# A change to a kernel

A Trainium2 kernel in Tile. Each change is traced through the code before it is run; then its result is given, and at the end why.

## The inputs

From the reference program:

~~~python
D_MODEL = 1024
BATCH = 1
SEQ = 512
DEPTH = 1
DEC_BATCH = 1
DEC_SEQ = 256
PAST_LEN = 128
N_META = 16
NORM_EPS = 1e-6
SSM_WIDTH = D_MODEL // 2
SSM_GROUP = 16
SSM_GROUPS = SSM_WIDTH // SSM_GROUP
SSM_STATE = 64
SSM_DT_MIN = 1e-3
SSM_DT_MAX = 1e-1
RET_HEADS = 4
RET_QK_DIM = 128
RET_V_DIM = 2 * RET_QK_DIM
RET_QK_WIDTH = RET_HEADS * RET_QK_DIM
RET_V_WIDTH = RET_HEADS * RET_V_DIM
RET_CHUNK = 128
ROPE_BASE = 10000.0
D_FF = ((-(-8 * D_MODEL // 3) + 255) // 256) * 256
IN_SPLITS = (SSM_WIDTH, RET_QK_WIDTH, RET_QK_WIDTH, RET_V_WIDTH, RET_V_WIDTH, D_MODEL, D_MODEL)
IN_WIDTH = sum(IN_SPLITS)
IN_SPLIT_POINTS = tuple(sum(IN_SPLITS[:i + 1]) for i in range(len(IN_SPLITS) - 1))
kernel_name = "hybrid_s5_retention_encoder"
_drawn_inputs = setup_inputs
def setup_inputs(seed: int = 0) -> dict:
    key = jax.random.key(seed)
    ks = jax.random.split(key, 24)
    f32 = jnp.float32
    def normal(k, shape):
        return jax.random.normal(k, shape, f32)
    def dense(k, fan_in, fan_out):
        return normal(k, (DEPTH, fan_in, fan_out)) * fan_in ** -0.5
    def gain(k, shape):
        return 1.0 + 0.02 * normal(k, shape)
    ssm_shape = (DEPTH, 2, SSM_GROUPS, SSM_STATE)
    b_shape = (DEPTH, 2, SSM_GROUPS, SSM_STATE, SSM_GROUP)
    c_shape = (DEPTH, 2, SSM_GROUPS, SSM_GROUP, SSM_STATE)
    n_idx = jnp.arange(SSM_STATE, dtype=f32)
    heads = jnp.arange(RET_HEADS, dtype=f32)
    decay_init = jnp.log(2.0 ** (5.0 + heads) - 1.0)
    return {
        "x_prompt": normal(ks[0], (BATCH, SEQ, D_MODEL)),
        "x_sample": normal(ks[1], (DEC_BATCH, DEC_SEQ, D_MODEL)),
        "meta_tokens": 0.5 * normal(ks[2], (N_META, D_MODEL)),
        "norm_mix_g": gain(ks[3], (DEPTH, D_MODEL)),
        "w_in": dense(ks[4], D_MODEL, IN_WIDTH),
        "ssm_lam_re": -0.5 + 0.01 * normal(ks[5], ssm_shape),
        "ssm_lam_im": jnp.pi * n_idx + 0.01 * normal(ks[6], ssm_shape),
        "ssm_log_step": jax.random.uniform(ks[7], (DEPTH, 2, SSM_GROUPS), f32,
                                           math.log(SSM_DT_MIN), math.log(SSM_DT_MAX)),
        "ssm_b_re": normal(ks[8], b_shape) * (2 * SSM_GROUP) ** -0.5,
        "ssm_b_im": normal(ks[9], b_shape) * (2 * SSM_GROUP) ** -0.5,
        "ssm_c_re": 0.5 * normal(ks[10], c_shape),
        "ssm_c_im": 0.5 * normal(ks[11], c_shape),
        "ssm_d": normal(ks[12], (DEPTH, SSM_WIDTH)),
        "w_ssm_glu": dense(ks[13], SSM_WIDTH, 2 * D_MODEL),
        "ret_decay_logit": decay_init + 0.01 * normal(ks[14], (DEPTH, 2, RET_HEADS)),
        "w_ret_out": dense(ks[15], RET_V_WIDTH, D_MODEL),
        "w_out": dense(ks[16], D_MODEL, D_MODEL),
        "norm_ffn_g": gain(ks[17], (DEPTH, D_MODEL)),
        "w_ffn_in": dense(ks[18], D_MODEL, 2 * D_FF),
        "w_ffn_out": dense(ks[19], D_FF, D_MODEL),
        "norm_final_g": gain(ks[20], (D_MODEL,)),
    }
def setup_inputs(seed=0):
    import zlib
    import numpy as np
    out = dict(_drawn_inputs(seed))
    spreads = {}
    factors = {'norm_mix_g': 3.965, 'ssm_lam_re': 8.0, 'norm_ffn_g': 4.087, 'norm_final_g': 2.958}
    for name, (base, spread) in spreads.items():
        noise = np.random.default_rng([zlib.crc32(name.encode()), seed]).standard_normal(out[name].shape)
        drawn = base * np.exp(spread * noise) if base else spread * noise
        out[name] = jnp.asarray(drawn.astype(out[name].dtype))
    for name, factor in factors.items():
        out[name] = (out[name] * factor).astype(out[name].dtype)
    return out
~~~

## The kernel

This version passes the check below. Parts that the changes do not touch are left out, as marked.

~~~python
import math
from collections import deque
import concourse.bass as bass
import concourse.tile as tile
from concourse import mybir
from concourse.masks import make_identity
F32 = mybir.dt.float32
F32R = mybir.dt.float32r
I32 = mybir.dt.int32
AF = mybir.ActivationFunctionType
ALU = mybir.AluOpType
PSUM = bass.MemoryType.PSUM
DRAM = bass.MemoryType.DRAM
D = 1024
NM = 16
SP = 512
SS = 256
NT = SP + SS
NA = NT + NM
KT = D // 128
H = 4
DV = 256
G = 32
DFF = 2816
KF = DFF // 128
EPS = 1e-6
MAGIC = 12582912.0
QSCALE = 128 ** -0.5
SPILL = 10
WR = 3
WH = 6
EARLY = (1, 2)
AH = 6
# ... lines 34 to 46 stand in the diff
    A = nc.scalar
    P = nc.gpsimd
    T = nc.tensor
    def pool(name, bufs=1, side=None, space=None):
        kw = {}
        if space is not None:
            kw["space"] = space
        if side is not None:
            kw["side"] = side
        if space is not DRAM:
            kw["reuse_waits"] = "tile"
        return tc.tile_pool(name=name, bufs=bufs, **kw)
    def raw(t):
        return t.bitcast(F32)
    def mm3(out, l, r, start, stop):
        T.matmul(out, l[0], r[0], start=start, stop=False)
        T.matmul(out, l[0], r[1], start=False, stop=False)
        T.matmul(out, l[1], r[0], start=False, stop=stop)
    def mm(out, l, r, start=True, stop=True):
        T.matmul(out, l, r, start=start, stop=stop)
    def tt(e, out, a, b, op):
        e.tensor_tensor(out=out, in0=a, in1=b, op=op)
    def ts(e, out, a, s1, op0, s2=None, op1=None):
        if op1 is None:
            e.tensor_scalar(out=out, in0=a, scalar1=s1, scalar2=None, op0=op0)
        else:
            e.tensor_scalar(out=out, in0=a, scalar1=s1, scalar2=s2, op0=op0, op1=op1)
    def stt(out, a, s, b, op0, op1):
        V.scalar_tensor_tensor(out=out, in0=a, scalar=s, in1=b, op0=op0, op1=op1)
    def act(out, a, f, **kw):
        A.activation(out=out, in_=a, func=f, **kw)
    MUL, ADD, SUB = ALU.mult, ALU.add, ALU.subtract
    ctx = []
    def enter(cm):
        p = cm.__enter__()
        ctx.append(cm)
# ... lines 83 to 91 left out
    kqscr = dr.tile([2 * H, 128, NA], F32, name="kqscr")
    vscr = dr.tile([H, 128, 6, DV], F32, name="vscr")
    vmscr = dr.tile([H, NM, DV], F32, name="vmscr")
    zscr = dr.tile([H, 128, 6, DV], F32, name="zscr")
    tabscr = dr.tile([H, 128, 6, 256], F32, name="tabscr")
    gascr = dr.tile([KT, 128, NT], F32, name="gascr")
    gbscr = dr.tile([KT, 128, NT], F32, name="gbscr")
# ... lines 99 to 113 left out
    wk = enter(pool("wk"))
    def load(src, p=None):
        if p is None:
            r = wk.tile([128, 1024], F32, name="wraw", tag="wraw", bufs=WR)
# ... lines 118 to 121 left out
    def convert(x, eng=V, p=wk, bufs=WH, tag="w"):
# ... lines 123 to 125 left out
        tt(eng, lo, x, raw(hi), SUB)
        return hi, lo
    def whole(src, **kw):
        box = []
        def first():
            box.append(load(src))
            return convert(box[0][:, 0:512], **kw)
        return [first, lambda: convert(box[0][:, 512:1024], **kw)]
    class Ops:
        def __init__(self, src, ahead):
            self.src, self.q, self.ahead = src, deque(), ahead
        def fill(self, n):
            while len(self.q) < n:
                f = next(self.src, None)
                if f is None:
                    return
                self.q.append(f())
        def next(self):
            self.fill(1)
            w = self.q.popleft()
            self.fill(self.ahead)
            return w
        def two(self):
            return [self.next(), self.next()]
    srcs = [I["win"][i] for i in range(44)] + [I["wro"][0], I["wro"][1]]
    for m in range(KT):
        srcs += ([I["wro"][m + 2]] if m + 2 < KT else []) + [I["wglu"][m]]
    raws = {}
    def fetch(*js):
        for j in js:
            if j < len(srcs) and j not in raws:
                raws[j] = load(srcs[j])
    def plain(j):
        def first():
            fetch(j, j + 1, j + 2)
# ... lines 161 to 169 left out
    def pair_unit(i):
# ... lines 171 to 174 left out
        def p1():
            fetch(j, j + 1, j + 2)
# ... lines 177 to 180 left out
        def p2():
            a11, a12, a21, a22 = pieces()
            tt(P, a11, a21, a11, SUB)
            return convert(a12)
        def p6():
            a11, a12, a21, a22 = pieces()
            w = convert(a11)
            tt(P, a12, a12, a11, SUB)
            tt(P, a11, a22, a11, SUB)
            return w
        def p4():
            w = convert(pieces()[3])
            fetch(j + 3)
            return w
        def p5():
            w = convert(pieces()[2])
            fetch(j + 4)
# ... lines 198 to 200 left out
    def wsl(w, off, n):
        return [x[:, off % 512:off % 512 + n] for x in w[off // 512]]
# ... lines 203 to 233 left out
    n1 = [n1p.tile([128, KT, NA], F32R, name=f"n1{s}") for s in ("hi", "lo")]
# ... lines 235 to 251 left out
    def tmp(n=G, dt=F32):
        nb[0] += 1
        return tp[-1].tile([128, n], dt, name=f"pt{nb[0]}", tag="pt", bufs=44 if tp[-1] is x0 else 12)
    def pexp(x, n):
# ... lines 256 to 263 left out
        stt(r, kf, -0.693359375, x, MUL, ADD)
        yield
        stt(r, kf, 2.12194440e-4, r, MUL, ADD)
# ... lines 267 to 269 left out
        for c in (1.0 / 720, 1.0 / 120, 1.0 / 24, 1.0 / 6, 0.5, 1.0):
            stt(p, p, c, r, ADD, MUL)
# ... lines 272 to 274 left out
        stt(x, p, 1.0, sc.bitcast(F32), ADD, MUL)
        yield
    def together(*gens):
        gens = list(gens)
        while gens:
            for g in list(gens):
                if next(g, gens) is gens:
# ... lines 282 to 289 left out
    def s5_params():
# ... lines 291 to 293 left out
        V.tensor_copy(out=dt, in_=prm[:, 2, :])
# ... lines 295 to 303 left out
        def angle():
# ... lines 305 to 308 left out
            yield from chain(
# ... lines 310 to 312 left out
                lambda: stt(r, kf, -c1, th, MUL, ADD),
                lambda: stt(r, kf, -c2, r, MUL, ADD),
                lambda: stt(r, kf, -c3, r, MUL, ADD),
# ... lines 316 to 318 left out
            def sine():
                ts(V, sn, zz, 1.0 / 362880, MUL)
                yield
                for c in (-1.0 / 5040, 1.0 / 120, -1.0 / 6):
                    stt(sn, sn, c, zz, ADD, MUL)
                    yield
                stt(sn, sn, 1.0, r, ADD, MUL)
                yield
            def cosine():
                ts(V, cs, zz, -1.0 / 3628800, MUL)
                yield
                for c in (1.0 / 40320, -1.0 / 720, 1.0 / 24, -0.5):
                    stt(cs, cs, c, zz, ADD, MUL)
# ... lines 332 to 335 left out
            for _ in range(2):
                s2, c2t = tmp(), tmp()
                yield from chain(
                    lambda: tt(V, c2t, sn, sn, MUL),
                    lambda: stt(s2, sn, 2.0, cs, MUL, MUL),
# ... lines 341 to 355 left out
        def powers():
            for st, n in ((1, 1), (2, 2), (4, 4)):
                ts_ = [x0.tile([128, 4, G], F32, name="pq", tag="pq", bufs=4)[:, :n] for _ in range(4)]
                ar = pw[:, 0, st:st + 1, :].to_broadcast([128, n, G])
                ai_ = pw[:, 1, st:st + 1, :].to_broadcast([128, n, G])
# ... lines 361 to 364 left out
                tt(V, pw[:, 0, st + 1:st + 1 + n, :], ts_[0], ts_[1], SUB)
                yield
                tt(V, pw[:, 1, st + 1:st + 1 + n, :], ts_[2], ts_[3], ADD)
                yield
        bts = [x0.tile([128, G, 16], F32, name="bt", tag="bt", bufs=2) for _ in range(2)]
        def inputs():
            t1, t2, t3, t4, cr, ci, nr = (tmp() for _ in range(7))
            ai = pw[:, 1, 1, :]
            yield from chain(
# ... lines 374 to 379 left out
                lambda: tt(V, t3, t3, t4, SUB),
# ... lines 381 to 387 left out
            tt(P, Bb[:, 0], Bb[:, 0], bts[0], SUB)
# ... lines 389 to 411 left out
    tp.append(x0)
    gmix = x0.tile([128, D], F32, name="gmix")
    braw = x0.tile([128, 2, G, 16], F32, name="braw")
    xts = [x0.tile([128, D], F32, name="xt", tag="xt", bufs=7) for _ in range(7)]
    nxs = [x0.tile([128, D], F32, name="nx", tag="nx", bufs=7) for _ in range(7)]
    rows = [128] * 6 + [NM]
    def load_x(i):
        src = I["meta"]
        if i < 6:
            src = I["xp"][128 * i:128 * i + 128] if i < 4 else I["xs"][128 * (i - 4):128 * (i - 4) + 128]
# ... lines 422 to 425 left out
    nc.sync.dma_start(out=prm, in_=I["s5p"])
    load_x(1)
    nc.sync.dma_start(out=gmix, in_=I["gmix"].to_broadcast([128, D]))
    load_x(2)
    fetch(0)
    load_x(3)
    fetch(1)
# ... lines 433 to 435 left out
    nc.sync.dma_start(out=braw, in_=I["s5b"])
    nc.sync.dma_start(out=Cc, in_=I["s5c"])
    nc.sync.dma_start(out=dcol[32:48], in_=I["s5d"])
    nc.sync.dma_start(out=eye[32:48], in_=I["eye"])
# ... lines 440 to 448 left out
    def scale_row(i):
        n = rows[i]
        stt(nxs[i][:n], xts[i][:n], rs[i][:, 0:1], gmix[:n], MUL, MUL)
    def n1_part(i, hf):
        return [x[:, hf * 4:hf * 4 + 4, 128 * i:128 * i + rows[i]] for x in n1]
    halves = {}
    def to_features(i):
        n = rows[i]
        halves[i] = []
        for hf in range(2):
# ... lines 459 to 462 left out
            halves[i].append(ps[:, :4 * n].rearrange("p (j c) -> p j c", j=4))
    def n1_hi(i):
        for hf, ps in enumerate(halves[i]):
            act(n1_part(i, hf)[0], ps, AF.Copy)
    def n1_lo(i):
        for hf, ps in enumerate(halves[i]):
            hi, lo = n1_part(i, hf)
            tt(V, lo, ps, raw(hi), SUB)
    def proj_block(ps, w, c0, width, kt=KT, act_src=n1, wofs=0, by_pass=False):
        if by_pass:
            for n, (i, j) in enumerate(((0, 0), (1, 0), (0, 1))):
                for k in range(kt):
                    mm(ps[:, :width], wsl(w, wofs + k * 128, 128)[i], act_src[j][:, k, c0:c0 + width],
                       n == 0 and k == 0, n == 2 and k == kt - 1)
            return
        for k in range(kt):
            mm3(ps[:, :width], wsl(w, wofs + k * 128, 128), [x[:, k, c0:c0 + width] for x in act_src],
                k == 0, k == kt - 1)
    def banks(ps):
        return [ps[:, 0], ps[:, 1]]
    def proj_fm(ps, w, meta=0, **kw):
        for b in range(2):
            proj_block(ps[:, b], w, 384 * b, 384 + meta * b, **kw)
    ups, uws = {}, {}
    def u_block(m, b):
        if b == 0:
            ups[m] = [single(), single()] if m == 2 else banks(pair())
        proj_block(ups[m][b], uws[m], 384 * b, 384 + NM * b, by_pass=m == 0 and b == 0)
# ... lines 491 to 502 left out
    def step(n):
        for _ in range(n):
            next(params, None)
# ... lines 506 to 555 left out
    BK = 4
    NB = G // BK
    def bank(b, pwt, t0, Bm, neg):
# ... lines 559 to 575 left out
        tt(P, er, er, tm, ADD if neg else SUB)
        tt(e2, ei, pr, bi, MUL)
        tt(e2, tn, pi, br, MUL)
        tt(e2, ei, ei, tn, SUB if neg else ADD)
        return er9, ei9
    def e_lane():
        def transposed(e):
            et = s5.tile([128, 2, BK, 128], F32, name="et", tag="et", bufs=2)
            for ri in range(2):
                ps = single()
                for g in range(BK):
                    T.transpose(ps[:, g * 128:(g + 1) * 128],
                                e[ri][:, g, 1:9].rearrange("p t h -> p (t h)"), ident)
                act(et[:, ri].rearrange("p g c -> p (g c)"), ps, AF.Copy)
            return et
        es = {0: bank(0, pwE, 0, Bb, False)}
        ets = {}
        yield
        es[1] = bank(1, pwE, 0, Bb, False)
        ets[0] = transposed(es[0])
        V.memset(X[64:128, :, :, 0:2], 0.0)
        V.memset(X[64:128, :, :, 66:67], 0.0)
        yield
        for b in range(NB):
            if b + 2 < NB:
# ... lines 601 to 606 stand in the diff
                psv = ps[:, :396].rearrange("p (g r c) -> p r g c", g=2, r=2)
                for gg in range(2):
                    g = g2 * 2 + gg
                    for ri in range(2):
                        mm(psv[:, ri, gg], et[:, ri, g, :], Vt[:, b * BK + g, :])
                gs = slice(b * BK + g2 * 2, b * BK + g2 * 2 + 2)
                act(X[0:64, :, gs, :], psv[0:64], AF.Copy)
                act(X[64:128, :, gs, 2:66], psv[64:128, :, :, 65:1:-1], AF.Copy)
                V.tensor_copy(out=X[64:128, :, gs, 67:99], in_=psv[64:128, :, :, 98:66:-1])
            if b == NB - 3:
                late_params()
            yield
    def scan_lane():
        Xf = X.rearrange("p r g c -> p (r g) c")
        A8f = A8.rearrange("p k r g -> p k (r g)")
        def step(dst, src, nseq, parts):
            pr = s5.tile([128, 2, 2, 64], F32, name="prod", tag="prod", bufs=1)
            pv = pr[:parts, :nseq]
            sh = [parts, nseq, 2, 64]
            def seqs(s0):
                a = Xf[:parts, :, s0:s0 + 65 * (nseq - 1) + 1:65] if nseq > 1 else Xf[:parts, :, s0:s0 + 1]
                return a.rearrange("p x s -> p s x")
            tt(V, pv, seqs(src)[:, :, None, :].to_broadcast(sh),
               A8f[:parts, None].to_broadcast(sh), MUL)
# ... lines 631 to 637 left out
        V.tensor_copy(out=X[0:64, :, :, 66:67], in_=X[0:64, :, :, 1:2])
# ... lines 639 to 642 left out
    def table_lane():
# ... lines 644 to 647 left out
        for b in range(NB + 2):
# ... lines 649 to 656 left out
            if b > 1:
                gs = slice((b - 2) * BK, (b - 1) * BK)
                ks = kss.pop(b - 2)
                k0 = ks[32:48, :, 0, :]
                tt(V, k0, k0, Dg[32:48, :, gs].rearrange("p h g -> p g h"), ADD)
                kd = kdscr[gs].rearrange("g h l k -> h g l k")
                nc.sync.dma_start(out=kd[:, :, 0:7], in_=ks[16:32, :, 2:9])
                nc.sync.dma_start(out=kd[:, :, 7:8], in_=ks[32:48, :, 0:1])
                nc.sync.dma_start(out=kd[:, :, 8:15], in_=ks[0:16, :, 1:8])
            if 0 < b < NB + 1:
# ... lines 667 to 669 left out
                ks = s5t.tile([48, BK, 9, 16], F32, name="ks", tag="ks", bufs=2)
                for g2 in range(BK // 2):
# ... lines 672 to 678 left out
                    act(ks[:, g2 * 2:g2 * 2 + 2].rearrange("p g j h -> p g (j h)"), psv, AF.Copy)
                kss[b - 1] = ks
# ... lines 681 to 740 left out
    def decay_params():
# ... lines 742 to 750 left out
        V.reciprocal(out=z, in_=z)
# ... lines 752 to 758 left out
        for c in (15, 13, 11, 9, 7, 5, 3):
            stt(s, s, 1.0 / c, zz, ADD, MUL)
# ... lines 761 to 763 left out
        stt(s, s, 1.0, z, ADD, MUL)
        yield
        stt(lgc, s, -2.0, l, MUL, ADD)
# ... lines 767 to 771 left out
        act(carry, lf, AF.Exp, scale=256.0)
        act(wm, lf[:16], AF.Exp, scale=midx[:, 0:1])
    def ret_tables():
        def rt():
            return s5.tile([128, 2, 256], F32, name="rt", tag="ys", bufs=2)
        for h in range(H):
            def dc(j):
                return dcols[:, j, h:h + 1]
            wq, wk_ = rt(), rt()
            act(wq[:, 0], jrow, AF.Exp, scale=dc(0), bias=dc(0))
            act(wq[:, 1], jrow, AF.Exp, scale=dc(4), bias=dc(5))
            yield
            act(wk_[:, 0], jrow, AF.Exp, scale=dc(1), bias=dc(2))
            act(wk_[:, 1], jrow, AF.Exp, scale=dc(3))
            nc.sync.dma_start(out=tabscr[h][:, 2:4], in_=wq)
# ... lines 787 to 789 left out
            dm, dt_ = rt(), rt()
            ts(V, dm, rel, 0.0, ALU.max, dc(0), MUL)
            yield
            ts(V, dt_, rel, 0.0, ALU.min, dc(4), MUL)
            tt(P, dm, dm, dt_, ADD)
            yield
            act(dm, dm, AF.Exp)
            yield
            nc.sync.dma_start(out=tabscr[h][:, 0:2], in_=dm)
# ... lines 799 to 804 left out
    def quarter(r, c):
        return [x[:, KH[r], TH[c]] for x in n1]
    B11, B21, T1, T2, B22, T3, T4 = range(7)
    nops = {B11: quarter(0, 0), B21: quarter(1, 0), B22: quarter(1, 1), T1: quarter(0, 1)}
    def rsum(out, op, c, eng):
        hi, lo = (raw(x[:, c]) for x in nops[op])
        tt(eng, out, hi, lo, ADD)
    def n1_split(op, c, x, eng=V):
        hi, lo = nops[op]
        act(hi[:, c], x, AF.Copy)
        tt(eng, lo[:, c], x, raw(hi[:, c]), SUB)
    def sums_lane():
        for c in range(4):
            b11, b12, b22 = (tc_.tile([128, 384], F32, name=n, tag=n) for n in ("b11", "b12", "b22"))
            rsum(b12, T1, c, P)
            rsum(b22, B22, c, P)
            tt(P, b22, b22, b12, SUB)
            rsum(b11, B11, c, P)
            yield
            n1_split(T3, c, b22)
            tt(P, b11, b11, b22, ADD)
            hi, lo = (raw(x[:, c]) for x in nops[B21])
            tt(P, b12, hi, b11, SUB)
            tt(P, b12, b12, lo, ADD)
            yield
            n1_split(T2, c, b11)
            n1_split(T4, c, b12)
            yield
    dlg = s5.tile([128, 8], F32, name="dlg")
    midx = s5.tile([16, 1], F32, name="midx")
    rel = s5.tile([128, 2, 256], F32, name="rel")
    jrow = s5.tile([128, 256], F32, name="jrow")
    tp.append(s5)
    lanes = {"e": e_lane(), "r": scan_lane(), "s": table_lane(), "y": y_lane(), "d": decay_lane()}
    clock = [0.0]
# ... lines 840 to 846 stand in the diff
        while events and events[0][0] <= clock[0] + 0.01:
            run_event(events.popleft()[1])
    cms = {}
    def run_event(name):
        nonlocal tn1, tc_
        if name == "free":
            for n in "es":
                for _ in lanes[n]:
                    pass
            leave(st_cm)
            leave(sp_cm)
            cms["tn"] = pool("tn1", side="right")
            tn1 = enter(cms["tn"])
            for op in (T4, T3, T2):
                nops[op] = [tn1.tile([128, 4, 384], F32R, name=f"n1t{op}{x}") for x in ("hi", "lo")]
            cms["tc"] = pool("tc", side="right")
            tc_ = enter(cms["tc"])
            lanes["c"] = sums_lane()
        else:
            next(lanes[name], None)
    tn1 = tc_ = None
    def stage():
        return s5.tile([128, NA], F32, name="sgst", tag="sgst", bufs=2)
    def kq_unit(i):
        meta = 0 if i % 2 else NM
        w = ws.two()
        ps = pair()
# ... lines 874 to 882 stand in the diff
        w = []
        for g in ((0, 1), (2, 3), (4, 5, 6)):
            pr = pair()
            ps = [pr[:, 0, :DV], pr[:, 1, :DV]] + ([single()[:NM, :DV]] if len(g) > 2 else [])
            for kh in range(2):
                if len(w) < 4:
                    w += ws.two()
                for p, j in zip(ps, g):
                    for k in range(4 * kh, 4 * kh + 4):
                        mm3(p, [x[:, k, 128 * j:128 * j + rows[j]] for x in n1], wsl(w, k * 256, 256),
                            k == 0, k == KT - 1)
                    yield HALF / 3
            s = stage()
            act(s[:, :512].rearrange("p (j c) -> p j c", j=2), pr[:, :, :DV], AF.Copy)
            nc.sync.dma_start(out=vscr[h][:, g[0]:g[0] + 2], in_=s[:, :512].rearrange("p (j c) -> p j c", j=2))
            if len(g) > 2:
                s = stage()
                act(s[:NM, :DV], ps[2], AF.Copy)
                nc.sync.dma_start(out=vmscr[h], in_=s[:NM, :DV])
    def plain_units():
        for i in range(2 * H):
            yield from kq_unit(i)
        for h in range(H):
            yield from v_unit(h)
    next(lanes["e"])
    u_block(0, 1)
    u_out(0)
    uws[3] = ws.two()
    u_block(1, 1)
    u_out(1)
    u_block(2, 1)
    u_out(2)
# ... lines 915 to 920 stand in the diff
    nc.sync.dma_start(out=rel, in_=I["rel"])
    nc.sync.dma_start(out=jrow, in_=I["jrow"])
    ws.ahead = WH - 2
    passed(0)
    for t in plain_units():
        passed(t)
    passed(1000)
    for g in lanes.values():
        for _ in g:
            pass
    leave(s5_cm)
    leave(cms["tc"])
    def ret_out(ps, w, ks):
        for b in range(2):
            for k in ks:
                mm3(ps[:, b, :384], wsl(w, k * 128, 128),
                    [x[:, k, b * 384:(b + 1) * 384] for x in zT], k == 0, k == KT - 1)
    leave(p1_cm)
    leave(pp_cm)
    pb_cm = pool("pb", bufs=8, space=PSUM)
    pb = enter(pb_cm)
    def bank():
        return pb.tile([128, 512], F32, name="bank", tag="bank")
    gp_cm = pool("gp", side="right")
    gp = enter(gp_cm)
    hp_cm = pool("hp")
    hp = enter(hp_cm)
    def small(name, bufs=1):
        return gp.tile([128, 384], F32, name=name, tag=name, bufs=bufs)
    def gate_pair(i, done):
        def prod(op):
            w = ws.next()
            ps = bank()[:, :384]
            for k in range(4):
                mm3(ps, [x[:, k * 128:(k + 1) * 128] for x in w], [x[:, k, :] for x in nops[op]], k == 0, k == 3)
# ... lines 956 to 962 left out
        yield
        tt(V, u1, prod(T2), q1, ADD)
        yield
        c12 = small("c", 4)
        tt(V, c12, prod(B22), u1, ADD)
        yield
        tt(V, u2, prod(T3), u1, ADD)
        yield
        c21 = small("c", 4)
        tt(V, c21, prod(T4), u2, ADD)
        done(i, 1, 0, c21)
        yield
        c22 = small("c", 4)
        p5 = prod(T1)
        tt(V, c12, p5, c12, ADD)
        done(i, 0, 1, c12)
        tt(V, c22, p5, u2, ADD)
        done(i, 1, 1, c22)
        yield
    def gate_done(i, r, c, x):
        act(x, x, AF.Sigmoid)
        nc.sync.dma_start(out=(gbscr if r else gascr)[i][:, TH[c]], in_=x)
    def gate_pairs():
        for i in range(KT):
# ... lines 987 to 994 stand in the diff
        lo = hp.tile(shape, F32R, name=name + "lo", tag=name + "lo")
        act(hi, src, AF.Copy)
        tt(eng, lo, src, raw(hi), SUB)
        return hi, lo
    def tab(h, name, j):
        t = hp.tile([128, 2, 256], F32, name=name, tag=name)
        nc.sync.dma_start(out=t, in_=tabscr[h][:, 2 * j:2 * j + 2])
        return t
    def rotated(i, n):
        x = hp.tile([128, NA], F32, name="kr", tag="qr" if i % 2 else "kr")
        s = hp.tile([128, NA], F32, name="sw", tag="sw", bufs=2)
        nc.sync.dma_start(out=x[:, :n], in_=kqscr[i][:, :n])
# ... lines 1007 to 1050 stand in the diff
        for j in range(4):
            T.transpose(ps[:, j * 128:(j + 1) * 128], kwT[:, j * 128:(j + 1) * 128], ident)
        kw = hilo("kw", [128, 512], ps)
        ps = bank()
        T.transpose(ps[:16, :128], kr[:, NT:], ident)
        kmw = hp.tile([16, 128], F32, name="kmw", tag="kmw")
        ts(V, kmw, ps[:16, :128], wm[:, h:h + 1], MUL)
        st[h]["kw"] = kw
        st[h]["km"] = hilo("km", [16, 128], kmw)
    def states(h):
        vhi, vlo = st[h]["v"]
        kw = st[h]["kw"]
        S0 = hp.tile([128, DV], F32, name="S0", tag="S0")
        S1 = hp.tile([128, DV], F32, name="S1", tag="S1")
        Sb = hp.tile([128, DV], F32, name="Sb", tag="Sb")
        pm = bank()
        mm3(pm[:, :256], st[h]["km"], st[h]["vm"], True, True)
        act(S0, pm[:, :256], AF.Copy)
        ps = bank()
        for j in range(2):
            mm3(ps[:, :256], [x[:, j * 128:(j + 1) * 128] for x in kw], [vhi[:, j], vlo[:, j]], j == 0, j == 1)
        for j in range(2, 4):
            mm3(ps[:, 256:], [x[:, j * 128:(j + 1) * 128] for x in kw], [vhi[:, j], vlo[:, j]], j == 2, j == 3)
        stt(S1, S0, carry[:, h:h + 1], ps[:, :256], MUL, ADD)
        act(Sb, ps[:, 256:], AF.Copy)
        st[h]["S"] = (S0, S1, Sb)
    def scores(h, ch):
        khl, qhl, dm = st[h]["k"], st[h]["q"], st[h]["dm"]
        ps = bank()
        for s_ in range(2):
            k0 = 256 * ch + 128 * s_
            mm3(ps[:, s_ * 256:(s_ + 1) * 256], [x[:, k0:k0 + 128] for x in khl],
                [x[:, 256 * ch:256 * ch + 256] for x in qhl], True, True)
        sr = hp.tile([128, 512], F32, name="sr", tag="sr", bufs=1)
        tt(V, sr, ps, dm.rearrange("p a b -> p (a b)"), MUL)
        st[h]["s", ch] = hilo("sT", [128, 512], sr)
    def outs(h, ch):
        vhi, vlo = st[h]["v"]
        S0, S1, Sb = st[h]["S"]
        qf, qb = st[h]["qf"], st[h]["qb"]
        shl = st[h]["s", ch]
        po = bank()
        for ct in range(2):
            o = po[:, ct * 256:(ct + 1) * 256]
            ql = slice(128 * ct, 128 * ct + 128)
            for s_ in range(2):
                mm3(o, [x[:, s_ * 256 + 128 * ct:s_ * 256 + 128 * ct + 128] for x in shl],
                    [vhi[:, 2 * ch + s_], vlo[:, 2 * ch + s_]], s_ == 0, False)
            if ch == 0:
                mm(o, qb[:, ql], Sb, False, False)
            mm(o, qf[:, ch, ql], (S1 if ch == 1 else S0), False, True)
        ss = hp.tile([128, 2], F32, name="ssr", tag="ssr", bufs=3)
        zo = hp.tile([128, 2, DV], F32, name="zo", tag="zo", bufs=1)
        for ct in range(2):
            act(zo[:, ct], po[:, ct * 256:(ct + 1) * 256], AF.Square, accum_out=ss[:, ct:ct + 1])
        r = rstd_of(ss, DV, hp, 2)
        for ct in range(2):
# ... lines 1108 to 1147 stand in the diff
    ztp = enter(zt_cm)
    zT = [ztp.tile([128, KT, NT], F32R, name=f"zT{s}") for s in ("hi", "lo")]
    g2_cm = pool("g2", side="right")
    g2 = enter(g2_cm)
    def z_load(h):
        if h < H:
            z = g2.tile([128, 6, DV], F32, name="z", tag="z", bufs=2)
            nc.sync.dma_start(out=z, in_=zscr[h])
            st[h]["z"] = z
    def z_features(h, r, c, sg):
        ps = bank()[:, :384]
        for i in range(3):
            T.transpose(ps[:, i * 128:i * 128 + 128], st[h]["z"][:, 3 * c + i, r * 128:(r + 1) * 128], ident)
        x = g2.tile([128, 384], F32, name="zx", tag="zx", bufs=2)
        tt(V, x, ps, sg, MUL)
        hi, lo = (t[:, 2 * h + r, TH[c]] for t in zT)
        act(hi, x, AF.Copy)
        tt(P, lo, x, raw(hi), SUB)
    todo = deque()
    def g_done(h, r, c, x):
# ... lines 1168 to 1180 stand in the diff
    p1_cm = pool("p1", bufs=4, space=PSUM)
    p1 = enter(p1_cm)
    def bank():
        return single()
    rps = []
    for m in range(2):
        w = ws.two()
        ps = pair()
# ... lines 1189 to 1195 stand in the diff
    leave(cms["tn"])
    leave(n1p_cm)
    wx_cm = pool("wx", side="right")
    wx = enter(wx_cm)
    we_cm = pool("we", side="right")
    we = enter(we_cm)
    mx_cms = [pool(n, side="right") for n in ("mxp2", "mxp1")]
    mxps = [enter(c) for c in mx_cms]
    mx2 = [mxps[0].tile([128, KT, 384], F32R, name=f"mx2{s}") for s in ("hi", "lo")]
    mx1 = [mxps[1].tile([128, KT, 384], F32R, name=f"mx1{s}") for s in ("hi", "lo")]
    gl_cm = pool("glp")
    glp = enter(gl_cm)
    yT = [glp.tile([128, 4, NT], F32R, name=f"yT{s}") for s in ("hi", "lo")]
    for m in range(4):
        yr = wx.tile([128, 8, 97], F32, name="yr", tag="nx2", bufs=2)
        nc.sync.dma_start(out=yr, in_=yscr[128 * m:128 * m + 128])
        for lo_, hi_, c0 in ((0, SP, 0), (SP, NT, 65)):
            n = (hi_ - lo_) // 8
            oh = yT[0][:, m, lo_:hi_].rearrange("p (c t) -> p t c", t=8)
            ol = yT[1][:, m, lo_:hi_].rearrange("p (c t) -> p t c", t=8)
            act(oh, yr[:, :, c0:c0 + n], AF.Copy)
            tt(V, ol, yr[:, :, c0:c0 + n], raw(oh), SUB)
    sgbs = []
    def ret_evac(m):
        ps, w = rps[m]
# ... lines 1221 to 1223 left out
        sgbs.append(sgb)
    for m in range(2):
        ret_out(*rps[m], range(6, KT))
        ret_evac(m)
    for m in range(KT):
        sga = glp.tile([128, 2, 384], F32, name="sga", tag="sga", bufs=1)
        nc.sync.dma_start(out=sga, in_=gascr[m].rearrange("p (b c) -> p b c", b=2))
        if m + 2 < KT:
            w = ws.two()
            ps = pair()
            rps.append((ps, w))
            ret_out(ps, w, range(KT))
# ... lines 1236 to 1246 left out
        for b, mxh in enumerate((mx1, mx2)):
            act(mxh[0][:, m], sg[:, b], AF.Copy)
            tt(V, mxh[1][:, m], sg[:, b], raw(mxh[0][:, m]), SUB)
# ... lines 1250 to 1254 left out
    for i in range(6):
        nc.sync.dma_start(out=hres[:, i], in_=I["xp"][128 * i:128 * i + 128] if i < 4
                          else I["xs"][128 * (i - 4):128 * (i - 4) + 128])
    nc.sync.dma_start(out=gffn, in_=I["gffn"].to_broadcast([128, D]))
# ... lines 1259 to 1263 left out
    def fetch2(m):
        if m < KF and m not in boxes:
            boxes[m] = load(I["wfi"][2 * m]), load(I["wfi"][2 * m + 1], fp if m % 2 else None)
    def ffn_early(m):
        box = []
        def p1():
            box.append(load(I["wfi"][2 * m]))
            return convert(box[0][:, 0:512])
        return [p1, lambda: convert(box[0][:, 512:1024])]
    def ffn_unit(m):
# ... lines 1274 to 1279 left out
        def s2():
            a11, a12, a21, a22 = pieces()
            tt(P, a11, a21, a11, SUB)
# ... lines 1283 to 1290 left out
        def p5():
# ... lines 1292 to 1296 left out
            tt(P, a12, a12, a11, SUB)
# ... lines 1298 to 1300 left out
        def p6():
            a11, a12, a21, a22 = pieces()
            w = convert(a11)
            tt(P, a11, a22, a11, SUB)
# ... lines 1305 to 1312 left out
    def weights_b():
        for kp in range(4):
            yield from whole(I["wo"][0, kp])
        for kp in range(2):
            yield from whole(I["wo"][1, kp])
        for kp in range(2, 4):
            yield from whole(I["wo"][1, kp], p=we, bufs=4, tag="e")
# ... lines 1320 to 1325 left out
    accs = [prs[:, 0, :], prs[:, 1, :]] + [single() for _ in range(4)]
    def mx_tile(i, k):
        return [x[:, k, 128 * (i % 3):128 * (i % 3) + 128] for x in (mx1 if i < 3 else mx2)]
    for k in range(KT):
        w = ws.next()
        for i in range(6):
            mm3(accs[i], mx_tile(i, k), w, k == 0, k == KT - 1)
    ws.ahead = 0
    wos = [ws.next() for _ in range(KT)]
# ... lines 1335 to 1345 left out
    def rows_transposed(nx):
        ps = []
        for hf in range(2):
# ... lines 1349 to 1352 left out
            ps.append(p.rearrange("p (q c) -> p q c", q=4))
        return ps
    def rows_first(ps, j, mid):
        b1 = wx.tile([128, 4, 128], F32, name="b1", tag="b1", bufs=3)
        for op in (B11, B21):
            hi, lo = at(op, j)
            act(hi, ps[op], AF.Copy)
            tt(V, lo, ps[op], raw(hi), SUB)
# ... lines 1361 to 1363 left out
    def rows_second(ps, j, nx, mid):
        b1 = keep[j]
        h21, l21 = (raw(x) for x in at(B21, j))
# ... lines 1367 to 1369 left out
        x3, x4 = (wx.tile([128, 4, 128], F32, name="xc", tag="xc", bufs=2) for _ in range(2))
        def low(e, op, x):
            tt(e, lo[op], x, raw(hi[op]), SUB)
        tt(V, x1, ps[0], b1, SUB)
        act(hi[T1], x1, AF.Copy)
        tt(V, x2, ps[1], x1, SUB)
        act(b1, ps[0], AF.Copy)
        tt(P, x4, h21, x2, SUB)
# ... lines 1378 to 1380 left out
        tt(V, x3, ps[1], b1, SUB)
        act(hi[B22], ps[1], AF.Copy)
        mid()
        tt(V, lo[B22], ps[1], raw(hi[B22]), SUB)
# ... lines 1385 to 1392 left out
    def col_half(i):
        ps = bank8()
        for k in range(KT):
            mm3(ps, mx_tile(i, k), wos[k], k == 0, k == KT - 1)
# ... lines 1397 to 1405 left out
    def scale_rows(i, nx, r):
        stt(nx, hres[:, i], r[:, 0:1], gffn, MUL, MUL)
    def product(op, w):
        ps = bank8()[:, :384]
        for k in range(4):
            mm3(ps, [x[:, k * 128:(k + 1) * 128] for x in w], [x[:, k, :] for x in n2[op]], k == 0, k == 3)
# ... lines 1412 to 1422 left out
        ps = col_half(i)
# ... lines 1424 to 1439 left out
    pre = {(m, op): product(op, ws.next()) for m in EARLY for op in (B11, B21)}
# ... lines 1441 to 1444 left out
    for op in (B11, B21):
        pre[0, op] = product(op, ws.next())
# ... lines 1447 to 1470 left out
    ffscr = dr.tile([SPILL, 128, NT], F32, name="ffscr")
    def prod(op):
        return product(op, ws.next())
# ... lines 1474 to 1499 left out
    for m in range(KF):
        fr = fp.tile([128, NT], F32, name="fr", tag="fr", bufs=KF - SPILL)
        ffs.append(fr)
        if m == KF - 1:
            break
        for _ in gated(m, prod, fr):
            pass
        if m == 3:
            nc.sync.dma_start(out=gfin, in_=I["gfin"].to_broadcast([128, D]))
# ... lines 1509 to 1518 left out
    def fback():
        return f2r.tile([128, NT], F32, name="fback", tag="fback", bufs=SPILL)
# ... lines 1521 to 1525 left out
    def aconv(x, eng):
        hi, lo = ahl()
        act(hi, x, AF.Copy)
        tt(eng, lo, x, raw(hi), SUB)
# ... lines 1530 to 1533 left out
    class Pair:
# ... lines 1535 to 1538 left out
        def load(self, hf):
            src = I["wfo"][hf, self.p]
# ... lines 1541 to 1548 left out
        def rest(self):
            self.w.append(self.load(1))
            for m in (2 * self.p, 2 * self.p + 1):
                if ffs[m] is None:
                    t = fback()
                    nc.sync.dma_start(out=t, in_=ffscr[m])
                    self.f.append(t)
                else:
                    self.f.append(ffs[m])
        def operands(self, op):
# ... lines 1559 to 1563 left out
            elif op == P2:
                tt(P, a21, a21, a22, ADD)
                tt(P, b12, b12, b11, SUB)
                a, b = a12, b21
            elif op == P5:
                tt(P, a11, a21, a11, SUB)
                a, b = a21, b12
            elif op == P6:
                tt(P, b12, b22, b12, SUB)
                tt(P, a12, a12, a11, SUB)
                a, b = a11, b12
            elif op == P3:
                tt(P, b21, b21, b12, SUB)
                tt(P, a11, a22, a11, SUB)
                a, b = a12, b22
            elif op == P7:
                tt(P, b11, b12, b11, SUB)
# ... lines 1581 to 1584 left out
    def f2src():
        for g in groups:
            prs = [Pair(p, j, g is groups[-1]) for j, p in enumerate(g)]
            if g is groups[-1]:
# ... lines 1589 to 1596 left out
    for n in range(1, 5):
        next(tail)
        ops.fill(n)
    for _ in tail:
# ... lines 1601 to 1609 left out
    def finish(i, r, spare=False):
        for q in range(2):
            yo = row_tile()
            cs = slice(512 * q, 512 * q + 512)
            if spare:
                act(yo, hres[:, i, cs], AF.Copy, scale=r[:, 0:1])
                tt(P, yo, yo, gfin[:, cs], MUL)
            else:
                stt(yo, hres[:, i, cs], r[:, 0:1], gfin[:, cs], MUL, MUL)
# ... lines 1619 to 1633 left out
    def products(accs, w, g, k):
        for i in range(3):
            mm3(accs[i], [x[:, 128 * i:128 * i + 128] for x in w[0]], w[1], k == 0, k == len(g) - 1)
    late = deque()
    for g in groups:
        last = g is groups[-1]
        for op in range(6 if last else 7):
            accs = [bank8() for _ in range(3)]
            for k in range(len(g)):
                products(accs, ops.next(), g, k)
                for _ in range(min(len(late), 3)):
                    late.popleft()()
            for i in range(3):
                late.extend(accumulate(op, i, accs[i]))
                if last and op == P2:
                    late.append(lambda i=i: first_half(i, h11(i)))
                if last and op == P7:
                    late.append(lambda i=i: first_half(3 + i, h22(i)))
    g = groups[-1]
    ks = [ops.next() for _ in g]
# ... lines 1654 to 1657 left out
    for i in range(3):
        ps = bank8()
        for k, (a, b) in enumerate(ks):
            mm3(ps, [x[:, 128 * i:128 * i + 128] for x in a], b, k == 0, k == len(g) - 1)
        if i == 0:
            finish(0, rs[0], spare=True)
        while late:
            late.popleft()()
        for f in accumulate(P4, i, ps):
            f()
        rs.append(second_half(3 + i, h21(i)))
# ... lines 1669 to 1678 left out
    act(yo, h21(2), AF.Copy, scale=rs[5][:, 0:1])
# ... lines 1680 to 1686 left out
def layout(x):
# ... lines 1688 to 1691 left out
    def fm(w2):
        k, n = w2.shape
        return w2.reshape(k // 128, 128, n // 128, 128).transpose(2, 1, 0, 3).reshape(n // 128, 128, k)
    def tm(w2):
        k, n = w2.shape
# ... lines 1697 to 1700 left out
    for h in range(H):
        parts += [fk[h:h + 1], fq[h:h + 1]]
    parts += [tv[h] for h in range(H)]
    for m in range(KT):
        parts += [fga[m:m + 1], fgb[m:m + 1]]
    parts.append(fm(g))
# ... lines 1707 to 1713 left out
    def dp(a):
        return np.asarray(a)[0].transpose((0, 2, 1) + tuple(range(3, np.asarray(a).ndim - 1))).reshape(
            (128, G) + np.asarray(a).shape[4:])
# ... lines 1717 to 1724 left out
    pos = np.concatenate([NM + np.arange(SP), NM + np.arange(SS), np.arange(NM)]).astype(f32)
    ang = (pos[None, :] * inv[:, None]).astype(f32).astype(np.float64)
    cs, sn = np.cos(ang), np.sin(ang)
    cosT = np.concatenate([cs, cs], axis=0)
    sinT = np.concatenate([-sn, sn], axis=0)
    p = np.arange(128)[:, None, None]
    rel = np.arange(256)[None, None, :] - p - 128 * np.arange(2)[None, :, None]
    return {
# ... lines 1733 to 1749 left out
        "cosT": c(cosT),
        "sinT": c(sinT),
# ... lines 1752 to 1756 left out
def kernel(**inputs):
# ... lines 1758 to 1761 left out
    ins = {k: nc.dram_tensor(f"in_{k}", a.shape, F32, kind="ExternalInput").ap() for k, a in arrays.items()}
    outs = {
        "yp": nc.dram_tensor("out_yp", (SP, D), F32, kind="ExternalOutput").ap(),
# ... lines 1765 to 1769 left out
    return (r.results[0]["out_yp"].reshape(1, SP, D), r.results[0]["out_ys"].reshape(1, SS, D))
~~~

## The check

Each version is built for the chip and then run in the instruction-level simulator with its race detector on. The run must end, and the outputs must be finite and agree with the reference within bounds. A version can fail by a data race, a semaphore race, a deadlock, NaN or inf, wrong values, a read of memory that it has not written, or a refusal by the build. The simulator fills memory that was never written with NaN and refuses most reads of bytes that still belong to an earlier tile. Tile gives a tile its slot at its first write; tiles of one tag take their slots in the order in which the code first writes them, while other ready work may be reordered; a deadlock over slots is found when the kernel is built. The race detector takes semaphore waits and drains, with what follows from them, as order. Queue order serves between TensorE's matmuls and transposes, except in the row-tile case below; on another engine it does not order a compute instruction's write after an earlier compute instruction's read, whatever the distance. It also counts as data races, when nothing orders them, two engines on one PSUM bank and 32-partition quadrant, reads included; two matmuls from different row tiles of one tiling mode into one bank and quadrant; and two Pool instructions in which different Q7 cores both read or both write the same 16 partitions, the cores being counted from each operand's start partition. A wait on an engine's compute instruction covers its earlier compute instructions. Most reads of SBUF or PSUM bytes last written under another tensor's name are refused, padding included.

## Change 1, to the kernel above

~~~diff
--- before.py
+++ after.py
@@ -34,13 +34,13 @@
 WARM = 24
 NPLAIN = 20
 HALF = 3.84
-E_DT = 1.92
-R_T = (16, 1.2)
-D_T = (20, 1.0)
-S_T = (16, 7.68)
+E_T = (0, 1.2)
+R_T = (20, 1.15)
+D_T = (22, 0.9)
+S_T = (20, 7.0)
 T_FREE = 92
 C_DT = 3.0
-Y_T = (88, 4)
+Y_T = (92, 4)
 N0 = 11
 def build(nc, tc, I, O):
     V = nc.vector
@@ -601,6 +601,7 @@
                 es[b + 2] = bank(b + 2, pwE, 0, Bb, False)
             if b + 1 < NB:
                 ets[b + 1] = transposed(es.pop(b + 1))
+            yield
             et = ets.pop(b)
             for g2 in range(BK // 2):
                 ps = single()
@@ -840,7 +841,7 @@
     def spread(name, t0, dt, n):
         return [(t0 + dt * i, name) for i in range(n)]
     events = deque(sorted(
-        spread("e", 0, E_DT, 8) + spread("r", *R_T, 64) + spread("s", *S_T, 10) + spread("d", *D_T, 90)
+        spread("e", *E_T, 16) + spread("r", *R_T, 64) + spread("s", *S_T, 10) + spread("d", *D_T, 90)
         + [(T_FREE, "free")] + spread("c", T_FREE + 0.1, C_DT, 12) + spread("y", *Y_T, 12), key=lambda e: e[0]))
     def passed(t):
         clock[0] += t
@@ -874,9 +875,14 @@
         s = stage()
         for b in range(2):
             n = 384 + meta * b
-            proj_block(ps[:, b], w, 384 * b, n)
-            act(s[:, 384 * b:384 * b + n], ps[:, b, :n], AF.Copy)
-            yield HALF
+            for kh in range(2):
+                for k in range(4 * kh, 4 * kh + 4):
+                    mm3(ps[:, b, :n], wsl(w, k * 128, 128), [x[:, k, 384 * b:384 * b + n] for x in n1],
+                        k == 0, k == KT - 1)
+                if kh == 0:
+                    yield HALF / 2
+            act(s[:, 384 * b:384 * b + n], ps[:, b, :n], AF.Copy, scale=QSCALE if i % 2 else 1.0)
+            yield HALF / 2
         nc.sync.dma_start(out=kqscr[i][:, :NT + meta], in_=s[:, :NT + meta])
     def v_unit(h):
         ws.ahead = 2
@@ -915,6 +921,7 @@
     u_block(3, 0)
     next(lanes["e"])
     u_block(3, 1)
+    fetch(6)
     u_out(3)
     nc.sync.dma_start(out=dlg, in_=I["dlg"].to_broadcast([128, 8]))
     nc.sync.dma_start(out=midx, in_=I["midx"])
@@ -987,8 +994,6 @@
             yield from gate_pair(i, gate_done)
     cosT = hp.tile([128, NA], F32, name="cosT")
     sinT = hp.tile([128, NA], F32, name="sinT")
-    nc.sync.dma_start(out=cosT, in_=I["cosT"])
-    nc.sync.dma_start(out=sinT, in_=I["sinT"])
     st = [dict() for _ in range(H)]
     def hilo(name, shape, src, eng=V):
         hi = hp.tile(shape, F32R, name=name + "hi", tag=name + "hi")
@@ -1007,44 +1012,57 @@
         nc.sync.dma_start(out=s[0:64, :n], in_=kqscr[i][64:128, :n])
         nc.sync.dma_start(out=s[64:128, :n], in_=kqscr[i][0:64, :n])
         return x[:, :n], s[:, :n]
-    def rope(x, s, n, scale):
-        if scale is None:
-            tt(V, x, x, cosT[:, :n], MUL)
-            tt(P, s, s, sinT[:, :n], MUL)
-        else:
-            stt(x, x, scale, cosT[:, :n], MUL, MUL)
-            stt(s, s, scale, sinT[:, :n], MUL, MUL)
+    def rope(x, s):
+        n = x.shape[1]
+        tt(P, s, s, sinT[:, :n], MUL)
+        tt(V, x, x, cosT[:, :n], MUL)
         tt(V, x, x, s, ADD)
-    def k_prep(h):
-        kr, ks = rotated(2 * h, NA)
-        kw = tab(h, "wk", 2)
-        rope(kr, ks, NA, None)
-        kwT = kw.rearrange("p a b -> p (a b)")
-        tt(P, kwT, kr[:, 0:SP], kwT, MUL)
-        st[h]["kr"], st[h]["kwT"] = kr, kwT
-        st[h]["k"] = hilo("kT", [128, NT], kr[:, :NT])
-    def q_prep(h):
-        qr, qs = rotated(2 * h + 1, NT)
-        wq = tab(h, "wq", 1)
-        rope(qr, qs, NT, QSCALE)
+    def k_load(h):
+        if h < H:
+            st[h]["kr"], st[h]["ks"] = rotated(2 * h, NA)
+            st[h]["kw"] = tab(h, "wk", 2)
+    def k_rope(h):
+        if h < H:
+            kr = st[h]["kr"]
+            rope(kr, st[h]["ks"])
+            kwT = st[h]["kw"].rearrange("p a b -> p (a b)")
+            tt(P, kwT, kr[:, 0:SP], kwT, MUL)
+            st[h]["kwT"] = kwT
+    def k_split(h):
+        st[h]["k"] = hilo("kT", [128, NT], st[h]["kr"][:, :NT])
+    def q_load(h):
+        if h < H:
+            st[h]["qr"], st[h]["qs"] = rotated(2 * h + 1, NT)
+            st[h]["wq"] = tab(h, "wq", 1)
+            st[h]["dm"] = tab(h, "dm", 0)
+    def q_rope(h):
+        rope(st[h]["qr"], st[h]["qs"])
+    def q_split(h):
+        qr, wq = st[h]["qr"], st[h]["wq"]
         st[h]["q"] = hilo("qT", [128, NT], qr)
         tt(P, wq[:, 1], qr[:, 0:256], wq[:, 1], MUL)
         qf = qr.rearrange("p (n c) -> p n c", n=3)
         tt(P, qf, qf, wq[:, 0:1].to_broadcast([128, 3, 256]), MUL)
         st[h]["qf"], st[h]["qb"] = qf, wq[:, 1]
-        st[h]["dm"] = tab(h, "dm", 0)
-    def v_prep(h):
-        vhi = hp.tile([128, 6, DV], F32R, name="vhi", tag="vhi")
-        vlo = hp.tile([128, 6, DV], F32R, name="vlo", tag="vlo")
-        for j in (0, 3):
+    def v_load(h, j):
+        if h < H:
+            if j == 0:
+                vm = hp.tile([16, DV], F32, name="vmr", tag="vmr")
+                nc.sync.dma_start(out=vm, in_=vmscr[h])
+                st[h]["vmr"] = vm
             vr = hp.tile([128, 3, DV], F32, name="vr", tag="vr")
             nc.sync.dma_start(out=vr, in_=vscr[h][:, j:j + 3])
-            act(vhi[:, j:j + 3], vr, AF.Copy)
-            tt(V, vlo[:, j:j + 3], vr, raw(vhi[:, j:j + 3]), SUB)
-        vm = hp.tile([16, DV], F32, name="vmr", tag="vmr")
-        nc.sync.dma_start(out=vm, in_=vmscr[h])
-        st[h]["v"] = (vhi, vlo)
-        st[h]["vm"] = hilo("vm", [16, DV], vm)
+            st[h]["vr"] = vr
+    def v_split(h, j):
+        if j == 0:
+            st[h]["v"] = [hp.tile([128, 6, DV], F32R, name=n, tag=n) for n in ("vhi", "vlo")]
+            st[h]["vm"] = hilo("vm", [16, DV], st[h]["vmr"])
+        vhi, vlo = st[h]["v"]
+        vr = st[h]["vr"]
+        act(vhi[:, j:j + 3], vr, AF.Copy)
+        tt(V, vlo[:, j:j + 3], vr, raw(vhi[:, j:j + 3]), SUB)
+        if j == 0:
+            v_load(h, 3)
     def k_states(h):
         kr, kwT = st[h]["kr"], st[h]["kwT"]
         ps = bank()
@@ -1108,40 +1126,60 @@
             ts(V, zo[:, ct], po[:, ct * 256:(ct + 1) * 256], r[:, ct:ct + 1], MUL)
         nc.sync.dma_start(out=zscr[h][:, 2 * ch:2 * ch + 2], in_=zo)
     ws.ahead = 4
-    k_prep(0)
-    q_prep(0)
-    v_prep(0)
-    for c in range(4):
+    filler = gate_pairs()
+    def f(n=1):
+        for _ in range(n):
+            next(filler, None)
+    def t1_split(c):
         x1, b1 = small("c", 4), small("c", 4)
         rsum(x1, T1, c, V)
         rsum(b1, B11, c, V)
         tt(V, x1, x1, b1, SUB)
         n1_split(T1, c, x1)
-    filler = gate_pairs()
-    def f(n=1):
-        for _ in range(n):
-            next(filler, None)
+    k_load(0)
+    nc.sync.dma_start(out=cosT, in_=I["cosT"])
+    nc.sync.dma_start(out=sinT, in_=I["sinT"])
+    q_load(0)
+    v_load(0, 0)
+    f()
+    t1_split(0)
+    f()
+    t1_split(1)
+    f()
+    t1_split(2)
+    f()
+    t1_split(3)
+    f()
+    k_rope(0)
+    f()
     for h in range(H):
-        f(5)
+        q_rope(h)
+        f()
         k_states(h)
-        f(2)
+        v_split(h, 0)
+        f()
+        k_split(h)
+        q_split(h)
+        f()
+        v_split(h, 1)
+        f()
         scores(h, 2)
         f()
         states(h)
+        k_load(h + 1)
         f()
         outs(h, 2)
         scores(h, 1)
-        if h + 1 < H:
-            k_prep(h + 1)
-        f(2)
+        f()
+        k_rope(h + 1)
+        f()
         outs(h, 1)
         scores(h, 0)
-        f(2)
+        f(3)
         outs(h, 0)
-        if h + 1 < H:
-            q_prep(h + 1)
-            v_prep(h + 1)
-        f()
+        q_load(h + 1)
+        v_load(h + 1, 0)
+        f(1 if h == 0 else 3)
     f(100)
     leave(hp_cm)
     zt_cm = pool("ztp")
@@ -1168,13 +1206,15 @@
         s = g2.tile([128, 384], F32, name="gs", tag="gs", bufs=2)
         act(s, x, AF.Sigmoid)
         tt(P, x, x, s, MUL)
-        todo.append(lambda: z_features(h, r, c, x))
+        todo.append([0, lambda: z_features(h, r, c, x)])
     z_load(0)
     for h in range(H):
         z_load(h + 1)
         for _ in gate_pair(h, g_done):
-            if len(todo) > 1:
-                todo.popleft()()
+            for t in todo:
+                t[0] += 1
+            if todo and todo[0][0] > 2:
+                todo.popleft()[1]()
     leave(pb_cm)
     pp_cm = pool("pp", bufs=2, space=PSUM)
     pp = enter(pp_cm)
@@ -1189,7 +1229,7 @@
         ret_out(ps, w, range(6))
         rps.append((ps, w))
         while todo:
-            todo.popleft()()
+            todo.popleft()[1]()
     man.__exit__(None, None, None)
     leave(g2_cm)
     leave(gp_cm)
~~~

### Trace

1. Hunks in order.
 - Constants: `E_T`, `R_T`, `D_T`, `S_T` and `Y_T` move the emission times of the lanes.
 - `e_lane`: an added `yield`, with 16 events instead of 8.
 - `kq_unit`: two yields per block; the Copy takes `scale=QSCALE` for odd `i`.
 - `fetch(6)` after `u_block(3, 1)`: tag `wraw`, 3 slots.
 - The cosT and sinT loads move later.
 - `k_prep`, `q_prep` and `v_prep` are split into load, rope and split parts, with tags such as kr, qr, sw, wk, wq, dm, vr, vmr, vhi and vlo.
 - Main retention loop: new order; `t1_split` is interleaved with `gate_pair(0)` on tag "c" (4 slots).
 - `todo`: entries carry an age.

2. Does the scan still follow the e lane in the code? Two printed `next(lanes["e"])` calls take the first two yields. The body then has 2 yields for each of 8 values of b, so 16 events at 0, 1.2, ..., 18.0 cover b = 0 to 7. The scan starts at 20. Writes of X are emitted first.

3. Late events: the 64 scan events end at 20 + 63 × 1.15 = 92.45, after "free" at 92. "free" drains only lanes "e" and "s", whose 10 events end at 20 + 63 = 83. The printed scan tile `prod` is in s5, which is left only after all lanes are exhausted. y starts at 92, where formerly it started at 88 against a scan end of 91.6, so the overlap with the scan is shorter now. The body of `y_lane` is left out.

4. `kq_unit`: for b=0, k = 0..3 starts the group at k=0, then a yield, then k = 4..7 stops it at k=7. Work run in between takes its own PSUM tiles. The parts are ordered `fk[h], fq[h]`, so odd `i` is q. Scaling q before the rotation gives the same product as scaling both halves in the old `rope`. `x.shape[1]` is 784 for k and 768 for q, and cosT has 784 columns.

5. `fetch(6)`: `if j < len(srcs) and j not in raws` prevents a second load. Its slot depends on earlier raws whose converts are partly in omitted lines; nothing printed shows a cycle.

6. Is T1 complete before it is multiplied? `gate_pair(0)` needs `prod(T1)` after its fifth printed yield, so in its sixth resume at the earliest. The order is f, split 0, f, split 1, f, split 2, f, split 3, f, `k_rope(0)`, f. All four column groups are split before the sixth f.

7. Slots of "c": x1 and b1 of each split take two. c12 takes one that is released and holds it until `prod(T1)`. The splits need only two at a time, and three are left beside c12's. Allocation takes from the free ones, so b1 of split 3 does not have to wait for c12's slot.

8. hp tags with one slot: `k_load(h + 1)` comes after `k_states(h)` and `k_split(h)`, the last readers of kr and kwT. `q_load(h + 1)` comes after `outs(h, 0)`, the last reader of qf and qb; dm's last reader, `scores(h, 0)`, is earlier too. sw has 2 slots, one each for k and q.

9. cosT and sinT: both `dma_start` calls are printed before `k_rope(0)`, their first reader. The bytes are written in time.

10. Value tiles. The old loop was `for j in (0, 3)`, with `j:j + 3` for both load and split, covering 0..2 and 3..5. The new calls are `v_split(h, 0)` and `v_split(h, 1)`. Is the second argument a part number or a block index? In the function it is used directly: `act(vhi[:, j:j + 3], vr, AF.Copy)` and `vlo[:, j:j + 3]`.
 - h=0, j=0: new vhi and vlo of [128, 6, 256]; blocks 0, 1, 2 are written from vscr blocks 0..2. Then `v_load(h, 3)` replaces `st[h]["vr"]` with vscr blocks 3..5.
 - h=0, j=1: the condition `j == 0` is false, so the same vhi is kept. The write goes to `vhi[:, 1:4]`, that is blocks 1, 2, 3, with the data of blocks 3, 4, 5. The shapes agree (three blocks), so no shape rule objects.
 - Blocks 4 and 5 of vhi and vlo, bytes 4096 to 6143 of each partition's 6144, are written by nothing.

11. Who reads them? `scores(0, 2)` only uses k, q and dm. `states(0)` reads vhi[:, 0] to vhi[:, 3], all written: finite, though blocks 1 to 3 hold the wrong rows. Next `outs(0, 2)` has `[vhi[:, 2 * ch + s_], vlo[:, 2 * ch + s_]]` with ch = 2, so blocks 4 and 5. These matmuls read bytes that this tile never got. The pool hp is entered after s5 was left; its bytes are either never written (NaN) or still another tile's, which is refused. No other writer closes it: the only printed writes of vhi and vlo are the two lines in `v_split`.

12. Other heads: a middle head (h=2) and the last one (h=3) take new tiles of tags vhi and vlo in the single slot and again write only blocks 0..3. Blocks 4 and 5 remain unwritten there too.

13. `todo` ages: c21 gets age 1 at the fifth printed yield and 2 at the sixth printed one; it is popped at the first yield of the next pair. c12 and c22 go at the second and third. By the printed part, before the new c12 only c22 is held, so four slots of "c" suffice. The remaining calls use `popleft()[1]()`, matching the list entries; z, with 2 slots, is read before `z_load(h + 2)`.

14. Weighing: the index fault of step 10 holds on every schedule. Its wrong but finite effect in `states(0)` comes earlier, yet only a final comparison would show it, while the read in `outs(0, 2)` stops the run first. No build rule for shape or engine is broken. The forecast is a read of unwritten or foreign bytes.

Verdict before the run: it reads memory that it has not written, or goes out of bounds (chance of passing: 2 in 100).

### Result

The version read memory that it had not written, or went out of bounds.

~~~text
RuntimeError: Attempt to read data for sbuf tensor vhi_3723 (id: 530) accessed memory that's potentially conflicting with
  - rel_612 (line 836, 
~~~

## Trying a fix

Step 10 found it: the call `v_split(h, 1)` passes a part number where the function takes a block index. The refused tensor `vhi_3723` is the `vhi` tile, whose blocks 4 and 5 stay unwritten; `rel_612` is the earlier s5 tile `rel` on those bytes. The message is cut after line 836.

~~~diff
--- before.py
+++ after.py
@@ -1162,5 +1162,5 @@
         q_split(h)
         f()
-        v_split(h, 1)
+        v_split(h, 3)
         f()
         scores(h, 2)
~~~

With 3 the second call writes blocks 3 to 5 from the `vr` tile that `v_load(h, 3)` filled, so all six blocks are written before `states(h)` and `outs(h, 2)` read them. The call stays in its place, so no slot or tile count changes. What remains is a fault that the refusal hid: wrong values, or a race in what runs later, such as in the aged `todo` entries. The trace found none. Chance of passing: 83 in 100.

The patched version passed the check.

The pass confirms that the block index was the fault and that no second one shows in the simulator; the patched version was not run on a chip. The patch cures the fault and gives up no overlap and no part of the change. Another place to mend is `v_split` itself, with its argument kept as a part number and three blocks per part. The change's other hunks passed only together, so none is proven alone.

## Why change 1 failed

The rule comes from the check: most reads of bytes last written under another tensor's name are refused. For most reads, a tile in a reused place therefore needs every block that is read to be written first. Before the change, one loop, `for j in (0, 3)`, gave the same `j` to the load and to the split, so the two could not disagree.

By the code a chip would be harmed too: the products for chunk 2 would use leftover bytes, and blocks 1 to 3 would hold rows of other blocks (not run).

The trace in hindsight. Steps 10 and 11 decided it, and they hold. The refusal settles step 11's open pair, never written or another tile's, for the latter.

Step 13 is false in "z, with 2 slots, is read before `z_load(h + 2)`". Entries left from head h are popped at the first three yields of the next head's pair, after `z_load(h + 2)` has stood at the top of that iteration. The patched version has the same order and passes.

Steps 3, 5, 6, 7 and 13 touch left-out lines; the counts of yields and of "c" tiles in `gate_pair` rest on its printed part. That part shows `done` for three of the four quarters only, so step 13's "only c22 is held" is not shown. The patched version ran with them unchanged.

To carry over. When a loop such as `for j in (0, 3)` is unrolled into calls, check whether each argument is a part number or a start index, and add up the blocks written against the blocks that any later instruction reads.
